# A change to a kernel

A Trainium2 kernel in raw Bass. Each change is traced through the code before it is run; then its result is given, and at the end why.

## The inputs

From the reference program:

~~~python
D_MODEL = 2048
BATCH = 1
SEQ = 256
DEPTH = 2
CHUNK = 64
N_MIXERS = 3
EPS = 1e-6
DA_HEAD_DIM = 128
DA_HEADS = D_MODEL // (2 * DA_HEAD_DIM)
DA_VALUE_DIM = 2 * DA_HEAD_DIM
Q_BLOCK = 128
S5_GROUP = 16
S5_GROUPS = D_MODEL // S5_GROUP
S5_STATE = 64
S5_DT_MIN = 0.001
S5_DT_MAX = 0.1
RET_QK_DIM = 256
RET_HEADS = D_MODEL // RET_QK_DIM
RET_V_DIM = 2 * RET_QK_DIM
ROPE_BASE = 10000.0
D_FF = 4 * D_MODEL
N_A = (DEPTH + N_MIXERS - 1) // N_MIXERS
N_B = (DEPTH + N_MIXERS - 2) // N_MIXERS
N_C = DEPTH // N_MIXERS
F32 = jnp.float32
DEPTH_2 = 1
FOX_HEAD_DIM = 128
FOX_WIDTH = D_MODEL // 2
FOX_HEADS = FOX_WIDTH // FOX_HEAD_DIM
RWKV_HEAD_DIM = 64
RWKV_WIDTH = D_MODEL // 2
RWKV_HEADS = RWKV_WIDTH // RWKV_HEAD_DIM
DECAY_LORA = max(32, int(round(D_MODEL ** 0.5 * 1.8 / 32)) * 32)
AAA_LORA = max(32, int(round(D_MODEL ** 0.5 * 1.8 / 32)) * 32)
RMS_EPS = 1e-6
GN_EPS = 64e-5
L2_EPS = 1e-12
FOX_COLS = sum(FOX_SIZES)
RWKV_COLS = sum(RWKV_SIZES)
def setup_inputs(seed=0):
    out = dict(first_inputs(seed))
    for name, value in second_inputs(seed + 1).items():
        if name != "x":
            out[name + "_2"] = value
    return out
def setup_inputs(seed=0):
    import zlib
    import numpy as np
    out = dict(_drawn_inputs(seed))
    spreads = {}
    factors = {'a_subln': 3.411,
     'b_a_re': 64.0,
     'b_a_im': 30.12,
     'b_log_dt': 36.576,
     'b_b_re': 41.192,
     'b_b_im': 44.288,
     'b_c_re': 42.984,
     'b_c_im': 45.912,
     'fox_forget_bias_2': 21.92,
     'rwkv_w2_2': 4.965,
     'rwkv_a0_2': 5.784,
     'rwkv_r_k_2': 3.746,
     'rwkv_ln_w_2': 4.389,
     'rwkv_ln_b_2': 8.0}
    for name, (base, spread) in spreads.items():
        noise = np.random.default_rng([zlib.crc32(name.encode()), seed]).standard_normal(out[name].shape)
        drawn = base * np.exp(spread * noise) if base else spread * noise
        out[name] = __import__('jax').numpy.asarray(drawn.astype(out[name].dtype))
    for name, factor in factors.items():
        out[name] = (out[name] * factor).astype(out[name].dtype)
    return out
~~~

## The kernel

This version passes the check below. Parts that the changes do not touch are left out, as marked.

~~~python
import math
from contextlib import ExitStack
import concourse.bass as bass
from concourse import mybir
F32 = mybir.dt.float32
F32R = mybir.dt.float32r
ALU = mybir.AluOpType
ACT = mybir.ActivationFunctionType
AX = mybir.AxisListType.X
P = 128
S = 256
MT = S // P
D = 2048
KT = D // P
NW = 512
UK = 2
UNITS = KT // UK
# ... lines 18 to 21 left out
SPLIT = 4
QT = D // NW
GROUPS = KT // 2
# ... lines 25 to 37 left out
R_HD = 64
R_HEADS = H1 // R_HD
# ... lines 40 to 45 left out
TC = 64
# ... lines 47 to 126 left out
def rwkv_steps():
# ... lines 128 to 141 left out
    for m in range(MT):
# ... lines 143 to 145 left out
        dve += [(name, m, k) for k in range(2) for name in ("gi", "x0", "xi")] + [("xt", m, k) for k in range(2)]
# ... lines 147 to 194 left out
def build(nc, I, out):
    with ExitStack() as ctx:
        def sb(name, shape, dt=F32):
            return ctx.enter_context(nc.sbuf_tensor(name, shape, dt))
        def sem(name):
            return ctx.enter_context(nc.semaphore(name))
        regions = {}
        def area(name, kib):
            base = (nc.sbuf_base + 31) // 32 * 32
            sb(name, [P, kib * 256])
            regions[name] = (base, kib * 1024)
        def at(region, offset_kib, name, shape, dt=F32):
            base, size = regions[region]
            nbytes = 4 * math.prod(shape[1:])
            assert offset_kib * 1024 + nbytes <= size, (name, offset_kib, nbytes, size)
            return nc.alloc_sbuf_tensor_at(name, shape, dt, offset=base + int(offset_kib * 1024))
        X = sb("X", [P, MT, D])
        raw = sb("raw", [P, RAW, UK, NW])
        wH = sb("wH", [P, SPLIT, UK, NW], F32R)
        wL = sb("wL", [P, SPLIT, UK, NW], F32R)
        area("stg", 8)
        area("low", 2)
        area("gain", 8)
        stg = at("stg", 0, "stgs", [P, 2, MT, NW])
        gain = at("gain", 0, "gains", [P, D])
# ... lines 220 to 227 stand in the diff
        gain2 = at("mix", 16, "gain2", [P, D])
        qT = at("hid", 0, "qT", [P, KT, S])
        kT = at("hid", 16, "kT", [P, KT, S])
        va = at("mix", 0, "va", [P, MT, D])
        oa = at("mix", 16, "oa", [P, MT, D])
        ms = at("mix", 32, "ms", [P, 2, 2, S])
        pd = at("mix", 36, "pd", [P, 2, S])
        pT = at("mix", 38, "pT", [P, 2, MT, P])
        osq = at("mix", 40, "osq", [P, DA_VD])
        subg = at("mix", 41, "subg", [P, DA_VD])
        lamv = at("mix", 42, "lamv", [P, 4, DA_HD])
        lamp = at("mix", 44, "lamp", [P, 2, DA_HD])
        sb_b = at("mix", 0, "sb_b", [P, 2, S5_P, S5_C])
        sb_bb = at("mix", 8, "sb_bb", [P, S5_C, 2, S5_P])
        sb_c = at("mix", 16, "sb_c", [P, 2, KT, 2, S5_P])
        sb_t = at("mix", 32, "sb_t", [P, S5_P, S5_C])
        sv = at("gain", 0, "sv", [P, 22, S5_P])
        pks = at("gain", 5.5, "pks", [P, 3, 2, S5_P])
        gA = at("mix", 0, "gA", [P, S5_C, 2, S5_P])
        sb_t2 = at("mix", 32, "sb_t2", [P, S5_C, S5_P])
        bT = at("mix", 16, "bT", [P, 2, KT, 2, S5_P])
        cT = at("mix", 36, "cT", [P, S5_PAIRS, 2, S5_C])
        bpad = at("mix", 0, "bpad", [P, S5_PAIRS, 2, 2, S5_C])
        FW = at("mix", 16, "FW", [P, S5_HP, 2, 5 * S5_C])
# ... lines 252 to 256 left out
        skT = at("gain", 5, "skT", [P, KT])
# ... lines 258 to 265 left out
        gt = at("xt", 0, "gt", [P, 3, 4, 2, S5_P])
        rt = at("xt", 6, "rt", [P, 4, 4, 2, S5_N])
        ft = at("xt", 14, "ft", [P, 3, 4, 2, S5_L * S5_C])
        ut = at("xt", 20, "ut", [P, 4, 4, S5_N])
        up = at("xt", 24, "up", [P, 2, 2 * P])
        dd = at("xt", 26, "dd", [P, 3, 4, S5_N])
# ... lines 272 to 274 left out
        zz = at("stg", 0, "zz", [P, 2, 2, 4, S5_N])
        xs = at("stg", 4, "xs", [P, 2, 2, 4, S5_N])
# ... lines 277 to 307 left out
        A4 = [at("xt", 8 + 16 * e, f"A4{e}", [P, 8, 4, TC]) for e in range(2)]
        XG = [at("stg", 4 * k, f"XG{k}", [P, 8, 2, TC]) for k in range(2)]
# ... lines 310 to 380 left out
        rs_by = small[:, 124:132].rearrange("p (m s) -> p m s", m=MT)
        rs4 = small[:, 132:136]
        ident = sb("ident", [P, P])
        dmask = sb("dmask", [P, P])
        acc = [[ctx.enter_context(nc.psum_tensor(f"acc{a}{m}", [P, NW], F32)) for m in range(MT)] for a in range(2)]
        tp = [ctx.enter_context(nc.psum_tensor(f"tp{b}", [P, 2, S], F32)) for b in range(2)]
        wk = [ctx.enter_context(nc.psum_tensor(f"wk{b}", [P, 2, S], F32)) for b in range(2)]
        raw_in = [sem(f"raw_in{j}") for j in range(RAW)]
        high_done = sem("high_done")
        split_done = sem("split_done")
        unit_used = sem("unit_used")
        acc_free = sem("acc_free")
        gain_first = [sem(f"gain_first{q}") for q in range(QT)]
        gain_spread = sem("gain_spread")
        ones_set = sem("ones_set")
        gain_in = sem("gain_in")
        x_in = [sem(f"x_in{q}") for q in range(QT)]
        ssum_done = sem("ssum_done")
        sumsq_done = sem("sumsq_done")
        std_done = sem("std_done")
        rstd_done = sem("rstd_done")
        scale_done = sem("scale_done")
        scale_own = sem("scale_own")
        x2_done = sem("x2_done")
        xn_done = sem("xn_done")
# ... lines 406 to 412 stand in the diff
        const_b = sem("const_b")
        mask_step = sem("mask_step")
        lam_in = sem("lam_in")
        lam_step = sem("lam_step")
        lam_exp = sem("lam_exp")
        d_pe, d_act, d_dve = sem("d_pe"), sem("d_act"), sem("d_dve")
        out_done = sem("out_done")
        s5_in = sem("s5_in")
        s5_act = sem("s5_act")
        s5_step = sem("s5_step")
        s5_pool = sem("s5_pool")
        s5_turn = sem("s5_turn")
        s5_back = sem("s5_back")
        s5_out = sem("s5_out")
        g_out = [sem(f"g_out{e}") for e in range(S5_L - 1)]
        s5_cin = sem("s5_cin")
        s5_bin = sem("s5_bin")
        powers_out = sem("powers_out")
        kernels_out = sem("kernels_out")
        phases_out = [sem("phases_out0"), sem("phases_out1")]
        powr_out = sem("powr_out")
        powr_in = sem("powr_in")
        rs_made = sem("rs_made")
        rs_summed = sem("rs_summed")
        rs_in = sem("rs_in")
# ... lines 438 to 466 left out
        block = ctx.enter_context(nc.Block())
        @block.sync
        def _(sp):
            t = Tally()
            def load(c, j, src, wide=False):
                sp.wait_ge(split_done, c * UNITS + (j + 1))
                dst = raw[:, j % RAW]
                if wide:
# ... lines 475 to 483 left out
            def stream_mlp(w1, w2):
# ... lines 485 to 487 left out
                with sp.Fori(0, FB) as b:
                    for c in range(4):
                        for j in range(UNITS):
                            load(b * 8 + (c0 + c), j, w1v[j % HALF][:, :, bass.ds(b * D + (2 * c + j // HALF) * S, S)], wide=True)
# ... lines 492 to 591 left out
        @block.gpsimd
        def _(pool):
# ... lines 594 to 657 left out
            def s5_tables():
# ... lines 659 to 676 left out
                wide = [P, S5_C // 4, S5_P]
                ar, ai = sv[:, 19].unsqueeze(1).broadcast_to(wide), sv[:, 12].unsqueeze(1).broadcast_to(wide)
# ... lines 679 to 800 left out
            def previous_tokens():
                for n in range(8):
                    par = 1 - n % 2
                    pool.wait_ge(acc_free, 2 * (SECOND_FILL + 8 + n) + 6)
                    pool.wait_ge(shift_out, 2 * n + 1)
                    pool.dma_start(prev[1:P], stg[0:P - 1, par]).then_inc(prev_in, 16)
                    pool.dma_start(prev[0:1, 1], stg[P - 1:P, par, 0]).then_inc(prev_in, 16)
# ... lines 808 to 849 left out
        @block.tensor
        def _(pe):
            t = Tally()
            def product(c, fill, par, aH, aL, mid=None, first=None, n=NW, between=None, slots=SLOTS):
                pe.wait_ge(acc_free, fill * 2 + 2)
                for j in range(UNITS):
                    if j == HALF and mid is not None:
                        mid()
                    if first is not None:
                        first(j)
                    if between is not None and j in slots:
                        between(slots.index(j))
                    pe.wait_ge(high_done, c * UNITS + (j + 1))
                    for u in range(UK):
                        k = j * UK + u
                        for m in range(MT):
                            rows, bank = slice(m * P, m * P + P), acc[par][m][:, 0:n]
                            nc.tensor.matmul(bank, aH[:, k, rows], wH[:, j % SPLIT, u, 0:n], start=k == 0, stop=False)
                            nc.tensor.matmul(bank, aL[:, k, rows], wH[:, j % SPLIT, u, 0:n], start=False, stop=False)
                    pe.wait_ge(split_done, c * UNITS + (j + 1 + RAW))
                    for u in range(UK):
                        k = j * UK + u
                        for m in range(MT):
                            rows, bank = slice(m * P, m * P + P), acc[par][m][:, 0:n]
                            last = nc.tensor.matmul(bank, aH[:, k, rows], wL[:, j % SPLIT, u, 0:n],
                                                    start=False, stop=k == KT - 1)
# ... lines 876 to 882 stand in the diff
                        wide = [w[:, j % SPLIT].rearrange("p u (a n) -> p (u a) n", a=2) for w in (wH, wL)]
                        if lead and j == 0:
                            pe.wait_ge(group_free, t.lead + 8)
                        if lead and j == 3:
                            pe.wait_ge(group_free, t.lead + 10)
                        pe.wait_ge(high_done, c * UNITS + (j + 1))
# ... lines 889 to 904 stand in the diff
                pe.wait_ge(group_free, n + 1)
                for src, dst in blocks:
                    last = nc.tensor.transpose(dst, src, ident[:])
                last.then_inc(group_done, 1)
            def turn_wide(src, ready=None):
                for g in range(GROUPS):
                    if ready:
                        ready(g)
                    n = t.group + g
                    turn(n, [(src[:, m, (2 * g + k) * P:(2 * g + k + 1) * P], tp[g % 2][:, k, m * P:m * P + P])
                             for k in range(2) for m in range(MT)])
                t.group += GROUPS
            def ready(n0):
                return lambda j: pe.wait_ge(group_free, n0 + j + 3)
            def turn_stg(n, par):
                for g in range(2):
                    turn(n + g, [(stg[:, par, m, (2 * g + k) * P:(2 * g + k + 1) * P],
                                  tp[g][:, k, m * P:m * P + P]) for k in range(2) for m in range(MT)])
            def norm_turn():
                n0 = t.group
                turn_wide(xn, lambda g: pe.wait_ge(xn_done, MT * (QT * t.norm + g // 2 + 1)))
                t.norm += 1
                return ready(n0)
            def lead_turn(q):
                pe.wait_ge(xn_done, MT * (QT * (t.norm - 1) + q + 1))
# ... lines 930 to 945 left out
            def mlp(after=None, tail=False):
                c0, f0, q0 = t.chunk, t.fill, t.square
                def block_of(b, lead=False, after=None, tail=False):
                    for c in range(4):
                        hidden(b * 8 + (c0 + c), b * 12 + (f0 + 2 * c), lead=lead and c == 0)
                        if after:
                            after(c)
                    for c in range(4):
                        product(b * 8 + (c0 + 4 + c), b * 12 + (f0 + 8 + c), c % 2, hH, hL,
                                mid=lead_mid(c - 1) if c and tail else None,
                                first=(lambda j: pe.wait_ge(hid_low, b * 8 + (q0 + j + 1))) if c == 0 else None)
# ... lines 957 to 971 left out
            def warm(n):
                for _ in range(n):
                    nc.tensor.matmul(acc[1][0][:, 0:P], ones[:], ones[:], start=True, stop=True)
# ... lines 975 to 989 left out
            c0, f0, g0 = t.chunk, t.fill, t.group
            def qk_turns(w, kind):
                c = 3 * w + kind
                pe.wait_ge(acc_free, 2 * (f0 + c) + 6)
# ... lines 994 to 1013 left out
            def sums(i):
                h, qt = i // 2, i % 2
                pe.wait_ge(acc_free, 4 + 2 * (f0 + 3 * (h // 2) + 3))
# ... lines 1017 to 1047 left out
            for c in range(12):
                product(c0 + c, f0 + c, c % 2, xH, xL, first=first_input if c == 0 else None,
# ... lines 1050 to 1059 left out
            product(c0 + 12, f0 + 12, 0, hH, hL, first=last_heads)
# ... lines 1061 to 1064 left out
            for c in range(13, 16):
                product(c0 + c, f0 + c, c % 2, hH, hL, mid=lead_mid(c - 13))
# ... lines 1067 to 1102 left out
            def awake(n):
                for _ in range(n):
                    nc.tensor.matmul(acc[0][0][:, 0:P], ones[:], ones[:], start=True, stop=True)
            t.norm += 1
            pe.wait_ge(acc_free, 2 * t.fill + 2)
            awake(15)
            pe.wait_ge(acc_free, 2 * t.fill + 4)
# ... lines 1110 to 1119 left out
            def inputs_of(b):
# ... lines 1121 to 1123 left out
                for h in range(2):
                    if h:
                        pe.wait_ge(s_pe, SPE["u0", b])
                    for e in range(2):
                        x = 2 * h + e
                        last = nc.tensor.transpose(acc[1][0][:, x * S5_N:(x + 1) * S5_N], up[quad[h], b % 2, e * P:(e + 1) * P],
# ... lines 1130 to 1143 left out
            def outputs_of(b):
# ... lines 1145 to 1148 left out
                for e in range(2):
                    for h in range(2):
                        x = 2 * h + e
                        for g in range(2):
                            o = acc[0][g][quad[h], e * 64:(e + 1) * 64]
# ... lines 1154 to 1157 left out
            def mixed_turn(j):
                pe.wait_ge(s_act, SACT["e", 2 * j + 1, 1])
                pe.wait_ge(group_free, n0 + j + 2)
                bank = acc[1][1][:].rearrange("p (a s) -> p a s", a=2)
# ... lines 1162 to 1169 left out
            def first_unit(j):
# ... lines 1171 to 1181 left out
                for u in range(UK):
                    k = GLU_FIRST[j] * UK + u
                    for m in range(MT):
                        rows = slice(m * P, m * P + P)
                        last = nc.tensor.matmul(banks[m], hH[:, k, rows], wL[:, j % SPLIT, u], start=False, stop=k == KT - 1)
# ... lines 1187 to 1212 left out
            c0, f0, g0 = t.chunk, t.fill, t.group
            def stg_turn(c):
                def mid():
                    pe.wait_ge(acc_free, 2 * (f0 + c) + 6)
# ... lines 1217 to 1247 left out
            for c in range(9):
                if c == 6:
                    pe.wait_ge(f_act, FACT["lo", 1])
                product(c0 + c, f0 + c - (c > 5), c % 2, xH, xL, mid=mid_of(c), first=lead_first if c == 0 else None,
# ... lines 1252 to 1287 left out
            for k in range(8):
                product(t.chunk + k, t.fill + k, (k + 1) % 2, xH, xL, between=lambda i: slot(3 * k + i))
# ... lines 1290 to 1294 left out
            B = [acc[0][0], acc[0][1], acc[1][0], acc[1][1]]
# ... lines 1296 to 1352 left out
            for k in range(8):
                product(t.chunk + k, t.fill + k, (k + 1) % 2, xH, xL, between=lambda i: prep_slot(3 * k + i))
# ... lines 1355 to 1364 left out
            pe.wait_ge(acc_free, 2 * t.fill + 4)
            half = [slice(0, TC), slice(TC, P)]
# ... lines 1367 to 1370 left out
            place = lambda p, c, lv: half[1 - c] if p % 2 and lv in (2, 4) else half[c]
            for m in range(MT):
                for j in range(4):
# ... lines 1374 to 1382 left out
                    for pp in range(2):
                        for v in range(2):
                            for e, c in quads:
                                p = 2 * j + pp
                                o = B[b0 + e][half[c], (2 * pp + v) * P:(2 * pp + v + 1) * P]
                                last = nc.tensor.matmul(o, bkT[m][half[e], p, v, half[c]], kkrT[m][half[e], p, :, half[c]],
# ... lines 1389 to 1391 left out
                for p in range(R_PAIRS):
                    for e, c in quads:
                        last = nc.tensor.matmul(B[2 * e][half[c], p * TC:(p + 1) * TC], kkrT[m][half[e], p, 0, half[c]],
                                                bkT[m][half[e], p, 0, half[c]], start=True, stop=True)
                RPE.mark(r_pe, last, "L", m)
                wait(name_dve=("A", m, 3, 1))
                for h in range(R_HEADS):
                    for c in range(2):
                        last = nc.tensor.matmul(B[6 + h // 8][half[c], (h % 8) * TC:(h % 8 + 1) * TC], A4[h // 8][half[c], h % 8, 2],
                                                vr[half[c], m, head(h)], start=True, stop=True)
# ... lines 1402 to 1429 left out
                for name, b0 in (("U", 0), ("W", 2)):
                    for h in heads:
                        for c in range(2):
                            src = kkh[m][half[c], head(h)] if name == "U" else AV[half[c], h]
                            last = nc.tensor.matmul(B[b0 + nat(h) // 8][half[c], (nat(h) % 8) * TC:(nat(h) % 8 + 1) * TC],
                                                    XG[h // 8][half[c], h % 8, 0], src, start=True, stop=True)
                    RPE.mark(r_pe, last, name, m)
                wait(("U", m, 1))
                for p in range(R_PAIRS):
                    for c, e in quads:
                        cols = slice(p * P + 64 * e, p * P + 64 * e + 64)
                        last = nc.tensor.matmul(B[c][half[e], p * TC:(p + 1) * TC], nU[m][half[c], cols], bt[m][half[c], cols],
                                                start=True, stop=True)
                RPE.mark(r_pe, last, "M", m)
                for p in range(R_PAIRS):
                    for c, e in quads:
                        cols = slice(p * P + 64 * e, p * P + 64 * e + 64)
                        last = nc.tensor.matmul(B[4 + c][half[e], p * TC:(p + 1) * TC], nU[m][half[c], cols], A4[e][half[c], p, 1],
# ... lines 1448 to 1450 left out
                for p in range(R_PAIRS):
                    for c, e in quads:
                        cols = slice(p * P + 64 * e, p * P + 64 * e + 64)
                        nc.tensor.matmul(B[2 + c][half[e], p * TC:(p + 1) * TC], kr[half[c], m, cols], vr[half[c], m, cols],
                                         start=True, stop=False)
                    for c, e in quads:
                        cols = slice(p * P + 64 * e, p * P + 64 * e + 64)
                        last = nc.tensor.matmul(B[2 + c][half[e], p * TC:(p + 1) * TC], bt[m][half[c], cols], nW[half[c], cols],
                                                start=False, stop=True)
                RPE.mark(r_pe, last, "N", m)
                for h in heads:
                    cols = slice((nat(h) % 8) * TC, (nat(h) % 8 + 1) * TC)
                    for c in range(2):
                        nc.tensor.matmul(B[6 + nat(h) // 8][half[c], cols], A4[h // 8][half[c], h % 8, 1], nW[half[c], head(h)],
                                         start=True, stop=False)
                    for c in range(2):
                        last = nc.tensor.matmul(B[6 + nat(h) // 8][half[c], cols], A4[h // 8][half[c], h % 8, 3], vr[half[c], m, head(h)],
                                                start=False, stop=True)
                RPE.mark(r_pe, last, "Y", m)
                for c in range(2):
# ... lines 1471 to 1476 left out
                    for p in range(R_PAIRS):
                        for e in range(2):
                            last = nc.tensor.matmul(B[c][half[e], p * TC:(p + 1) * TC], MM[half[e], c, p], ST[half[e], c, p],
# ... lines 1480 to 1482 left out
                    for p in range(R_PAIRS):
                        for e in range(2):
                            last = nc.tensor.matmul(B[4 + e][half[c], p * TC:(p + 1) * TC], kkrT[m][half[e], p, 1, half[c]], ST[half[e], c, p],
# ... lines 1486 to 1490 left out
            c0, f0, g0 = t.chunk, t.fill, t.group + 4
# ... lines 1492 to 1494 left out
            for c in range(4):
                for j in range(UNITS):
                    par = j // HALF
                    if j % HALF == 0:
                        pe.wait_ge(acc_free, (f0 + 2 * c + par) * 2 + 2)
# ... lines 1500 to 1509 left out
                    for u in range(UK):
                        k = j * UK + u
                        for m in range(MT):
                            rows, bank = slice(m * P, m * P + P), acc[par][m][:]
                            nc.tensor.matmul(bank, xH[:, k, rows], wH[:, j % SPLIT, u], start=k % 8 == 0, stop=False)
                            nc.tensor.matmul(bank, xL[:, k, rows], wH[:, j % SPLIT, u], start=False, stop=False)
                    pe.wait_ge(split_done, (c0 + c) * UNITS + (j + 1 + RAW))
                    for u in range(UK):
                        k = j * UK + u
                        for m in range(MT):
                            rows, bank = slice(m * P, m * P + P), acc[par][m][:]
                            last = nc.tensor.matmul(bank, xH[:, k, rows], wL[:, j % SPLIT, u], start=False, stop=k % 8 == 7)
# ... lines 1522 to 1532 left out
            def last_high(j, m):
                for u in range(UK):
                    k, rows = j * UK + u, slice(m * P, m * P + P)
                    nc.tensor.matmul(acc[1][m][:], hH[:, k, rows], wH[:, j % SPLIT, u], start=k == 0, stop=False)
                    nc.tensor.matmul(acc[1][m][:], hL[:, k, rows], wH[:, j % SPLIT, u], start=False, stop=False)
            def last_low(j, m):
                for u in range(UK):
                    k, rows = j * UK + u, slice(m * P, m * P + P)
                    last = nc.tensor.matmul(acc[1][m][:], hH[:, k, rows], wL[:, j % SPLIT, u], start=False, stop=k == KT - 1)
                return last
            c = t.chunk + 3
            pe.wait_ge(acc_free, (t.fill + 3) * 2 + 2)
# ... lines 1545 to 1559 left out
        @block.scalar
        def _(act):
            t = Tally()
            def split(c, half, small=False, units=None):
                for j in units or range(half * HALF, half * HALF + HALF):
# ... lines 1565 to 1568 left out
                    nc.scalar.copy(wH[:, j % SPLIT, :, 0:n], raw[:, j % RAW, :, 0:n]).then_inc(high_done, 1)
# ... lines 1570 to 1613 left out
            def high(n, nh, bank, dst):
                act.wait_ge(group_done, n + 1)
                nc.scalar.copy(dst, tp[bank][:]).then_inc(group_high, 1)
# ... lines 1617 to 1633 left out
            def added(q):
                act.wait_ge(acc_free, t.x_ready - MT * (QT - 1 - q))
            def lead_begins():
                t.lead = t.group
                t.group += GROUPS
                t.norm += 1
            def lead_high(q):
                for g in (2 * q, 2 * q + 1):
                    high(t.lead + g, None, g % 2, xH[:, 2 * g:2 * g + 2])
            def lead_square(q, count=1):
                if q == QT - 1:
                    nc.scalar.activation(small[:, 103 + t.norm:104 + t.norm], eps, ACT.Sqrt)
                if q:
                    act.wait_ge(sumsq_done, MT * (QT * (t.norm - 1) + q))
                for m in range(MT):
                    nc.scalar.activation(wk[m][:].rearrange("p a s -> p (a s)"), X[:, m, q * NW:(q + 1) * NW], ACT.Square,
                                         accum_out=ssq[:, m, q:q + 1]).then_inc(sumsq_done, 1)
            def lead_root():
                act.wait_ge(ssum_done, t.norm)
                nc.scalar.activation(std, ss, ACT.Sqrt, bias=eps, scale=1.0 / D).then_inc(std_done, 1)
            def lead_ends(ready, n=2):
                split(t.chunk, 1, units=range(4, 4 + n))
                lead_high(3)
                split(t.chunk, 1, units=range(4 + n, 8))
                ready(3)
                lead_square(3)
                lead_root()
            def mlp(after=None, ready=added, tail=False):
                lead_ends(ready, 1)
# ... lines 1663 to 1683 stand in the diff
                            lead_high(c - 5)
                        last = after and b == FB - 1 and c == 7
# ... lines 1686 to 1692 stand in the diff
                if after:
                    for b in range(1, FB):
                        block_of(b, after=lambda c: after(8 * b + c))
                else:
                    with act.Fori(1, FB - 1 if tail else FB) as b:
                        block_of(b)
                t.chunk += 8 * FB
                t.fill += 12 * FB
                t.square += 8 * FB
                t.x_ready = 4 + 2 * t.fill
                if tail:
                    lead_begins()
                    block_of(FB - 1, tail=True)
            act.dma_start(gain[0:1, 0:NW], I["norm_mix"][0:1, 0:NW]).then_inc(gain_first[0], 16)
            act.wait_ge(const_b, 3)
            act.dma_start(lamv[:], I["a_lambda"].rearrange("o a d -> o (a d)").broadcast_to([P, 4 * DA_HD])).then_inc(lam_in, 16)
            act.dma_start(subg[:], I["a_subln"].broadcast_to([P, DA_VD])).then_inc(lam_in, 16)
            lead_begins()
            lead_high(0)
            split(0, 0, units=(0,))
            for q in range(1, QT):
                split(0, 0, units=(q,))
                lead_high(q)
            g0 = t.group
# ... lines 1717 to 1726 left out
            def qk_turned(w, kind):
                for g in range(2):
# ... lines 1729 to 1731 left out
                    nc.scalar.copy(dst[:, k:k + 2], tp[g][:]).then_inc(group_free, 1)
            def qkv_out(c):
# ... lines 1734 to 1737 left out
                for m in range(MT):
                    dst = stg[:, c % 2, m]
# ... lines 1740 to 1743 left out
                    nc.scalar.activation(dst, acc[c % 2][m][:], ACT.Copy, scale=rstd[:, m:m + 1]).then_inc(acc_free, 1)
# ... lines 1745 to 1751 left out
            def turned_probs(i):
# ... lines 1753 to 1756 left out
                nc.scalar.copy(pT[:, i % 2].rearrange("p k q -> p (k q)")[:, 0:nk], tp[i % 2][:, 0, 0:nk]).then_inc(group_free, 1)
            def outs(i):
# ... lines 1759 to 1761 left out
                DACT.mark(d_act, nc.scalar.copy(o, tp[i % 2][:, 1]), "out", i)
# ... lines 1763 to 1823 left out
            def s5_square(q, f):
                act.wait_ge(acc_free, 2 * (f + q) + 6)
# ... lines 1826 to 1837 left out
            nc.scalar.copy(rs4, tp[0][:, 0, 0:S5_L]).then_inc(rs_in, 1)
# ... lines 1839 to 1852 left out
            def turned_inputs(b):
# ... lines 1854 to 1856 left out
                SACT.mark(s_act, nc.scalar.copy(ut[:, b % 4].rearrange("p x n -> p (x n)"), acc[1][0][:, 0:4 * S5_N]), "t", b)
# ... lines 1858 to 1868 left out
            def gelus(b):
# ... lines 1870 to 1877 left out
                for g in range(2):
                    y = acc[0][g][:, 0:P].rearrange("p (e s c) -> p s e c", e=2, s=S5_L)
                    SACT.mark(s_act, nc.scalar.activation(o[:, :, :, g], y, ACT.Gelu_apprx_tanh), "e", b, g)
            permuted(0)
            for k in range(S5_B + 5):
# ... lines 1883 to 1893 left out
                if k >= 6 and k % 2 == 0:
                    j = (k - 6) // 2
                    act.wait_ge(group_done, n0 + j + 1)
                    nc.scalar.copy(hH[:, j:j + 9:8].rearrange("p k (n s) -> p k s n", s=S5_L),
                                   acc[1][1][:].rearrange("p (k s n) -> p k s n", k=2, s=S5_L)).then_inc(group_high, 1)
# ... lines 1899 to 1902 left out
            c0, f0 = t.chunk, t.fill
# ... lines 1904 to 1910 left out
            def gate(c):
# ... lines 1912 to 1916 left out
                for m in range(MT):
                    bank = acc[0][m][:] if c else tp[m][:].rearrange("p a s -> p (a s)")
                    nc.scalar.activation(stg[:, (c // 2) % 2, m], bank, ACT.Sigmoid).then_inc(acc_free, 1)
# ... lines 1920 to 1933 left out
            c0, f0, g0 = t.chunk, t.fill, t.group
# ... lines 1935 to 1944 left out
            def small_out():
                act.wait_ge(f_pe, FPE["lT",])
                FACT.mark(f_act, nc.scalar.copy(lT[0:LORA], tp[0][0:LORA]), "lT")
                FACT.mark(f_act, nc.scalar.activation(nct[0:F_HEADS], tp[1][0:F_HEADS, 0], ACT.Copy, scale=-1.0 / F_SCALE), "nc")
            def second_turned(c):
                if c < 4:
                    for g in range(2):
# ... lines 1952 to 1954 left out
                        nc.scalar.copy(dst[:, k:k + 2], tp[g][:]).then_inc(group_free, 1)
# ... lines 1956 to 1959 left out
            def second_out(c):
# ... lines 1961 to 1963 left out
                for m in range(MT):
                    r = rboth[:, m:m + 1]
                    src = acc[c % 2][m][:]
                    if c < 4 or 9 <= c < 17:
                        dst = stg[:, c % 2, m]
                    elif 5 <= c < 9:
                        dst = (fv if c < 7 else fz)[:, m, ((c - 1) % 2) * NW:((c - 1) % 2 + 1) * NW]
                    elif c > 16:
                        dst = stg[:, c % 2, m]
# ... lines 1973 to 1981 left out
                    elif c > 16:
                        nc.scalar.activation(dst, src, ACT.Sigmoid, scale=r).then_inc(acc_free, 1)
                    else:
                        nc.scalar.activation(dst, src, ACT.Copy, scale=r).then_inc(acc_free, 1)
                if c > 16:
                    n = c - 17
                    act.wait_ge(acc_free, 2 * (f0 + 16 + n) + 6)
                    act.dma_start(gates[n // 4][:, :, (n % 4) * NW:(n % 4 + 1) * NW], stg[:, c % 2]).then_inc(gate_out[c % 2], 16)
# ... lines 1990 to 1997 left out
            def fox_turned(i):
                nk = (i % 2 + 1) * P
                act.wait_ge(f_pe, FPE["ft", i])
                FACT.mark(f_act, nc.scalar.copy(fpT[:, i % 2].rearrange("p k q -> p (k q)")[:, 0:nk], tp[i % 2][:, 0, 0:nk]), "ft", i)
            def fox_out(i):
                h, qt = i // 2, i % 2
                act.wait_ge(f_pe, FPE["fv", i])
                FACT.mark(f_act, nc.scalar.copy(fo[:, qt, h * F_HD:(h + 1) * F_HD], tp[i % 2][:, 1, 0:F_HD]), "fv", i)
# ... lines 2006 to 2022 left out
            B = [acc[0][0], acc[0][1], acc[1][0], acc[1][1]]
# ... lines 2024 to 2028 left out
            def prep_slot(p):
                if p == 2:
                    RACT.mark(r_act, nc.scalar.copy(decayR[:], decay[:]), "decay")
# ... lines 2032 to 2038 left out
                if s == 1:
# ... lines 2040 to 2047 left out
                    RACT.mark(r_act, nc.scalar.copy(sgH[m][:], sg[m][:]), "sgH", m)
# ... lines 2049 to 2060 left out
                if s in (7, 9):
                    if s == 7:
                        act.wait_ge(r_dve, RDVE["bt", m])
                    for i in range(2 * s - 14, 2 * s - 10):
                        dst = (bkT if i < 4 else kkrT)[m][:, 4 * (i % 2):4 * (i % 2) + 4, (i // 2) % 2]
                        act.wait_ge(r_pe, RPE["T", m, i])
                        RACT.mark(r_act, nc.scalar.copy(dst, C[i % 4].rearrange("p (a t) -> p a t", a=4)), "T", m, i)
            slot_chunks(prep_slot, lambda k: second_out(17 + k))
            t.fill += 24
            def high_half(k0):
                for g in range(4):
                    high(t.group + g, None, g % 2, xH[:, k0 + 2 * g:k0 + 2 * g + 2])
# ... lines 2073 to 2077 left out
            for m in range(MT):
                act.wait_ge(r_pe, RPE["AV", m])
                for e in range(2):
                    RACT.mark(r_act, nc.scalar.copy(AV[:, 8 * e:8 * e + 8].rearrange("p a s -> p (a s)"), B[6 + e]), "AV", m, e)
                for lv in range(1, LEVELS + 2):
                    for k in range(2):
                        act.wait_ge(r_pe, RPE["H", m, lv, k])
                        for i in range(2):
                            x, b = XG[k].rearrange("p (a i) v t -> p a i v t", i=2)[:, :, i], B[4 + 2 * k + i]
                            if 1 < lv < LEVELS:
                                h = nc.scalar.copy(x.rearrange("p a v t -> p a (v t)"), b.rearrange("p (a w) -> p a w", a=4))
                            else:
                                h = nc.scalar.copy(x[:, :, 1 if lv == 1 else 0], b[:, 0:4 * TC].rearrange("p (a t) -> p a t", a=4))
# ... lines 2091 to 2098 left out
                for c in range(2):
                    RACT.mark(r_act, nc.scalar.copy(MM[:, c].rearrange("p a s -> p (a s)"), B[c]), "M", m, c)
                act.wait_ge(r_pe, RPE["Y", m])
                for q in range(2):
                    RACT.mark(r_act, nc.scalar.copy(yy[m][:, q * NW:(q + 1) * NW], B[6 + q]), "Y", m, q)
# ... lines 2104 to 2140 left out
            for m in range(MT):
                act.wait_ge(acc_free, t.x_ready - 1 + m)
# ... lines 2143 to 2151 left out
        @block.vector
        def _(dve):
            t = Tally()
            def split(c, half, small=False, units=None):
                for j in units or range(half * HALF, half * HALF + HALF):
# ... lines 2157 to 2208 left out
            def low_of(g):
                low(t.high + g, g % 2, xH[:, 2 * g:2 * g + 2], xL[:, 2 * g:2 * g + 2])
# ... lines 2211 to 2220 left out
            def lead_gain(q, g=gain, fill=None, glu=None):
                cols = slice(q * NW, (q + 1) * NW)
                for m in range(MT):
                    if fill is not None:
                        dve.wait_ge(acc_free, 2 * fill + 5 + m)
# ... lines 2226 to 2228 left out
            def lead_low(q):
                for g in (2 * q, 2 * q + 1):
                    low(t.lead_high + g, g % 2, xH[:, 2 * g:2 * g + 2], xL[:, 2 * g:2 * g + 2])
# ... lines 2232 to 2242 left out
            def add_scaled(c, par, cols):
                done(c)
                for m in range(MT):
                    x = X[:, m, cols]
                    nc.vector.scalar_tensor_tensor(x, acc[par][m][:], rstd_sq[:, m:m + 1], x, ALU.mult, ALU.add).then_inc(acc_free, 1)
# ... lines 2248 to 2250 left out
                dve.wait_ge(std_done, t.norm + 1)
                nc.vector.reciprocal(rstd, std).then_inc(rstd_done, 1)
                dve.wait_ge(rstd_done, t.norm + 1)
                dve.wait_ge(gain_in, 32)
                for q in order:
                    cols = slice(q * NW, (q + 1) * NW)
                    for m in range(MT):
                        nc.vector.scalar_tensor_tensor(xn[:, m, cols], X[:, m, cols], rstd[:, m:m + 1], gain[:, cols],
                                                       ALU.mult, ALU.mult).then_inc(xn_done, 1)
                t.norm += 1
            def add_to_x(c, par, cols):
                done(c)
                for m in range(MT):
                    nc.vector.tensor_tensor(X[:, m, cols], X[:, m, cols], acc[par][m][:], ALU.add).then_inc(acc_free, 1)
            def mlp(after=None, tail=None):
                lead_ends(1)
                nc.vector.tensor_tensor(rstd_sq, rstd, rstd, ALU.mult).then_inc(scale_own, 1)
                t.scale += 1
                dve.wait_ge(scale_own, t.scale)
                c0, f0, q0 = t.chunk, t.fill, t.square
                def block_of(b, after=None, entry=False, tail=None):
                    def low_of(h):
                        dve.wait_ge(hid_high, b * 8 + (q0 + h + 1))
                        nc.vector.tensor_tensor(hL[:, 2 * h:2 * h + 2], stg[:, h % 2, :, 0:S],
# ... lines 2275 to 2283 stand in the diff
                        if 1 <= c <= 4:
                            low_of(2 * c - 1)
                        if c < 4:
                            squared(2 * c)
                        if tail and c >= 5:
                            lead_low(c - 5)
                        last = after and b == FB - 1 and c == 7
                        split(b * 8 + (c0 + c + 1), 0, units=(0, 1, 2) if last else None)
                        if c < 4:
                            low_of(2 * c)
                            squared(2 * c + 1)
                        else:
                            add_scaled(b * 8 + (c0 + c), c % 2, slice((c - 4) * NW, (c - 3) * NW))
                            if tail:
                                if c == 4:
                                    tail()
                                lead_gain(c - 4, gain2, fill=b * 12 + (f0 + 4 + c))
                        if after:
                            after(c)
                block_of(0, after, entry=True)
                if after:
                    for b in range(1, FB):
                        block_of(b, after=lambda c: after(8 * b + c))
                else:
# ... lines 2308 to 2316 left out
            nc.vector.sem_inc(acc_free, 4)
# ... lines 2318 to 2450 left out
            def factors():
# ... lines 2452 to 2462 left out
                for o, op, p0, q0 in ((15, ALU.add, (11, 0), (12, 1)), (16, ALU.subtract, (12, 0), (11, 1))):
                    link(nc.vector.tensor_tensor(sv[:, 17], sv[:, p0[0]], sv[:, p0[1]], ALU.mult))
                    link(nc.vector.tensor_tensor(sv[:, 18], sv[:, q0[0]], sv[:, q0[1]], ALU.mult))
# ... lines 2466 to 2476 left out
            def input_matrices(n):
                wide = [P, S5_P, S5_C]
                cr, ci = sv[:, 15].unsqueeze(2).broadcast_to(wide), sv[:, 16].unsqueeze(2).broadcast_to(wide)
# ... lines 2480 to 2488 left out
            def phases():
                dve.wait_ge(s5_turn, 1)
                for g in range(2):
                    half = slice(64 * g, 64 * g + 64)
                    src = wk[0][half].rearrange("p a s -> p (a s)")[:, 0:3 * P].rearrange("p (v s g) -> p v s g", v=3, g=2)
                    nc.vector.tensor_copy(srs[half], src[:, :, :, g]).then_inc(s5_back, 1)
            def turned_matrices(b, dst, sign):
                for g in range(2):
                    half = slice(64 * g, 64 * g + 64)
                    src = wk[b % 2][half].rearrange("p a s -> p (a s)").rearrange("p (s g c) -> p s g c", g=2, c=S5_C)
                    nc.vector.tensor_scalar(dst(half, (b % 4) * 16, b // 4, g), src[:, :, g], sign if b >= 4 else 1.0,
                                            None, ALU.mult).then_inc(s5_back, 1)
            def output_matrices(b):
                dve.wait_ge(s5_turn, b + 2)
                turned_matrices(b, lambda half, s0, r, g: cT[half, s0:s0 + 16, r], -1.0)
            def input_matrices_turned(b):
                dve.wait_ge(s5_pool, S5_HIGH if b < 4 else S5_CLEAR)
                dve.wait_ge(s5_turn, b + 10)
                turned_matrices(half_order[b], lambda half, s0, r, g: bpad[half, s0:s0 + 16, r, g], 1.0)
# ... lines 2508 to 2581 left out
            wide = [P, MT, S5_L]
            nc.vector.tensor_tensor(rs_by, rstd.unsqueeze(2).broadcast_to(wide), every4.unsqueeze(1).broadcast_to(wide),
# ... lines 2584 to 2622 left out
            for k in range(S5_B + 5):
# ... lines 2624 to 2628 left out
                if k >= 6 and k % 2 == 0:
# ... lines 2630 to 2632 left out
                    nc.vector.tensor_tensor(tokens(hL), acc[1][1][:].rearrange("p (k s n) -> p k s n", k=2, s=S5_L),
# ... lines 2634 to 2640 left out
            c0, f0 = t.chunk, t.fill
# ... lines 2642 to 2644 left out
            def glu(c):
# ... lines 2646 to 2648 left out
                for m in range(MT):
                    g = stg[:, (c // 2) % 2, m]
                    cols = slice((c // 2) * NW, (c // 2 + 1) * NW)
                    dve.wait_ge(acc_free, 2 * (f0 + c - 1) + 6 + m)
                    nc.vector.tensor_tensor(g, g, acc[1][m][:], ALU.mult).then_inc(acc_free, 1)
                    dve.wait_ge(acc_free, 2 * (f0 + c) + 4 + m + 1)
# ... lines 2655 to 2677 left out
            c0, f0 = t.chunk, t.fill
# ... lines 2679 to 2705 left out
            def shift_mix(n):
# ... lines 2707 to 2713 left out
                nc.vector.tensor_tensor(o, prev[:], stg[:, c % 2], ALU.subtract).then_inc(shift_mul, 1)
# ... lines 2715 to 2719 left out
                nc.vector.tensor_tensor(o, o, stg[:, c % 2], ALU.add).then_inc(shift_out, 2)
# ... lines 2721 to 2770 left out
            B = [acc[0][0], acc[0][1], acc[1][0], acc[1][1]]
            B = [b[:] for b in B] + C
            hd = lambda t: t.rearrange("p (h n) -> p h n", n=R_HD)
            wide = lambda t: t.unsqueeze(2).broadcast_to([P, R_HEADS, R_HD])
# ... lines 2775 to 2791 left out
            def keys_scaled(m):
# ... lines 2793 to 2798 left out
                step(TT(hd(kk[:]), hd(kk[:]), wide(rsm[:, 2]), ALU.mult), "kk", m)
# ... lines 2800 to 2858 left out
            def low_half(k0, parts=range(4)):
                for g in parts:
                    low(t.high + g, g % 2, xH[:, k0 + 2 * g:k0 + 2 * g + 2], xL[:, k0 + 2 * g:k0 + 2 * g + 2])
# ... lines 2862 to 2869 left out
            def end_centre(m):
                y = yy[m]
                own("nm", m)
                step(TT(hd(y[:]), hd(y[:]), wide(rsm[:, 3]), ALU.add), "yc", m)
# ... lines 2874 to 2880 left out
            def end_gated(m):
                y = yy[m]
                own("vs", m)
                step(TT(hd(y2[:]), hd(vr[:, m]), wide(rsm[:, 8 + m]), ALU.mult), "bv", m)
# ... lines 2885 to 2887 left out
                step(TT(hd(y[:]), hd(y[:]), wide(rsm[:, 7]), ALU.mult), "yn", m)
# ... lines 2889 to 2897 left out
            def gate_ahead():
                step(TT(hd(y2[:]), hd(vr[:, 1]), wide(rsm[:, 9]), ALU.mult), "bv", 1)
# ... lines 2900 to 2904 left out
            def end_last():
# ... lines 2906 to 2909 left out
                step(TT(hd(y[:]), hd(y[:]), wide(rsm[:, 7]), ALU.mult), "yn", 1)
# ... lines 2911 to 2915 left out
            for m in range(MT):
# ... lines 2917 to 2938 left out
                for k in range(2):
                    own("gi", m, k)
                    step(TT(XG[k][:, :, 0], A4[k][:, :, 0], over(level[:, 1, 0:TC]), ALU.mult), "xt", m, k)
# ... lines 2942 to 2989 left out
            c0, f0, h0 = t.chunk, t.fill, t.high
# ... lines 2991 to 2994 left out
            def gated(c, g):
                dve.wait_ge(unit_used, (c0 + c) * UNITS + ((g + 1) * HALF + SPLIT))
                dve.wait_ge(gates_in[c % 2], 32 * (c // 2 + 1))
                for m in range(MT):
                    v = gg[:, c % 2, g, m]
                    TT(v, v, acc[g][m][:], ALU.mult).then_inc(acc_free, 1)
            def mixed(c):
# ... lines 3002 to 3004 left out
                dve.wait_ge(acc_free, 2 * (f0 + 2 * c) + 8)
                for m in range(MT):
                    TT(stg[:, c % 2, m], gg[:, c % 2, 0, m], gg[:, c % 2, 1, m], ALU.add).then_inc(mix_done, 1)
# ... lines 3008 to 3029 left out
            for m in range(MT):
                dve.wait_ge(last_done, m + 1)
                nc.vector.tensor_tensor(X[:, m, cols], X[:, m, cols], acc[1][m][:], ALU.add).then_inc(acc_free, 1)
                dve.wait_ge(acc_free, 2 * (t.fill + 3) + 5 + m)
# ... lines 3034 to 3063 left out
~~~

## The check

Each version is built for the chip and then run in the instruction-level simulator with its race detector on. The run must end, and the outputs must be finite and agree with the reference within bounds. A version can fail by a data race, a semaphore race, a deadlock, NaN or inf, wrong values, a read of memory that it has not written, or a refusal by the build. The simulator fills memory that was never written with NaN and refuses most reads of bytes that still belong to an earlier tile.

## Change 1, to the kernel above

~~~diff
--- before.py
+++ after.py
@@ -220,8 +220,8 @@
         area("xt", 32)
         area("hid", 32)
         area("mix", 48)
-        xH = at("xt", 0, "xH", [P, KT, S], F32R)
-        xL = at("xt", 16, "xL", [P, KT, S], F32R)
+        xHL = at("xt", 0, "xHL", [P, 2, KT, S], F32R)
+        xH, xL = xHL[:, 0], xHL[:, 1]
         hH = at("hid", 0, "hH", [P, KT, S], F32R)
         hL = at("hid", 16, "hL", [P, KT, S], F32R)
         xn = at("mix", 0, "xn", [P, MT, D])
@@ -406,7 +406,8 @@
         group_done = sem("group_done")
         group_high = sem("group_high")
         group_free = sem("group_free")
-        relu_done = sem("relu_done")
+        low_term = sem("low_term")
+        square_done = sem("square_done")
         hid_high = sem("hid_high")
         hid_low = sem("hid_low")
         const_a = sem("const_a")
@@ -876,7 +877,6 @@
                     last.then_inc(unit_used, 1)
             def hidden(c, fill, lead=False):
                 for half in range(2):
-                    tile = [acc[half][m][:, 0:S] for m in range(MT)]
                     pe.wait_ge(acc_free, (fill + half) * 2 + 2)
                     for i in range(HALF):
                         j = half * HALF + i
@@ -889,16 +889,15 @@
                         for u in range(2 * UK):
                             k = 2 * UK * i + u
                             for m in range(MT):
-                                block = wide[0][:, u, m * P:(m + 1) * P]
-                                nc.tensor.matmul(tile[m], block, xH[:, k], start=k == 0, stop=False)
-                                nc.tensor.matmul(tile[m], block, xL[:, k], start=False, stop=False)
+                                nc.tensor.matmul(acc[half][m][:], wide[0][:, u, m * P:(m + 1) * P], xHL[:, :, k],
+                                                 start=k == 0, stop=False)
                         if lead and j == 1:
                             lead_turn(3)
                         pe.wait_ge(split_done, c * UNITS + (j + 1 + RAW))
                         for u in range(2 * UK):
                             k = 2 * UK * i + u
                             for m in range(MT):
-                                last = nc.tensor.matmul(tile[m], wide[1][:, u, m * P:(m + 1) * P], xH[:, k],
+                                last = nc.tensor.matmul(acc[half][m][:, 0:S], wide[1][:, u, m * P:(m + 1) * P], xH[:, k],
                                                         start=False, stop=k == KT - 1)
                         last.then_inc(unit_used, 1)
             def turn(n, blocks):
@@ -1663,21 +1662,21 @@
                 c0, f0, q0 = t.chunk, t.fill, t.square
                 def block_of(b, after=None, entry=False, tail=False):
                     def high_of(h):
-                        act.wait_ge(acc_free, b * 24 + (2 * (f0 + h) + 6))
+                        act.wait_ge(square_done, b * 8 + (q0 + h + 1))
                         nc.scalar.copy(hH[:, 2 * h:2 * h + 2], stg[:, h % 2, :, 0:S]).then_inc(hid_high, 1)
-                    def rectified(h):
+                    def low_terms(h):
                         act.wait_ge(unit_used, (b * 8 + (c0 + h // 2)) * UNITS + (h % 2 * HALF + HALF + SPLIT))
                         if h >= 2:
                             act.wait_ge(hid_low, b * 8 + (q0 + h - 1))
                         for m in range(MT):
-                            nc.scalar.activation(stg[:, h % 2, m, 0:S], acc[h % 2][m][:, 0:S], ACT.Relu).then_inc(relu_done, 1)
+                            nc.scalar.copy(stg[:, h % 2, m, 0:S], acc[h % 2][m][:, S:2 * S]).then_inc(low_term, 1)
                     for c in range(8):
                         if c or not entry:
                             split(b * 8 + (c0 + c), 1)
                         if 1 <= c <= 4:
                             high_of(2 * c - 1)
                         if c < 4:
-                            rectified(2 * c)
+                            low_terms(2 * c)
                         if tail and c >= 5:
                             added(c - 5)
                             lead_square(c - 5)
@@ -1686,7 +1685,7 @@
                         split(b * 8 + (c0 + c + 1), 0, units=(0, 1, 2) if last else None)
                         if c < 4:
                             high_of(2 * c)
-                            rectified(2 * c + 1)
+                            low_terms(2 * c + 1)
                         if after:
                             after(c)
                 block_of(0, after, entry=True)
@@ -2275,9 +2274,12 @@
                                                 hH[:, 2 * h:2 * h + 2].bitcast(F32), ALU.subtract).then_inc(hid_low, 1)
                     def squared(h):
                         for m in range(MT):
-                            dve.wait_ge(relu_done, b * 16 + (2 * (q0 + h) + m + 1))
+                            dve.wait_ge(low_term, b * 16 + (2 * (q0 + h) + m + 1))
                             r = stg[:, h % 2, m, 0:S]
-                            nc.vector.tensor_tensor(r, r, acc[h % 2][m][:, 0:S], ALU.mult).then_inc(acc_free, 1)
+                            nc.vector.tensor_tensor(r, r, acc[h % 2][m][:, 0:S], ALU.add).then_inc(acc_free, 1)
+                        dve.wait_ge(acc_free, b * 24 + (2 * (f0 + h) + 6))
+                        r = stg[:, h % 2, :, 0:S]
+                        nc.vector.scalar_tensor_tensor(r, r, 0.0, r, ALU.max, ALU.mult).then_inc(square_done, 1)
                     for c in range(8):
                         if c or not entry:
                             split(b * 8 + (c0 + c), 1)
~~~

### Trace

1. Hunks in order.
 - Allocation: `xH` and `xL` become views of `xHL` [P, 2, KT, S] F32R at "xt" offset 0.
 - Semaphores: `relu_done` goes; `low_term` and `square_done` arrive.
 - `hidden`: two 256-column wH matmuls become one 512-column matmul over the whole bank `acc[half][m]`. The wL matmul still writes columns 0:S.
 - Scalar engine: `rectified` becomes `low_terms`, a copy of columns S:2S into `stg[:, h % 2, m, 0:S]`. `high_of` waits `square_done` instead of `acc_free`.
 - Vector engine: `squared` adds columns 0:S to stg, waits on `acc_free`, then does max-and-multiply in place over both m.

2. Does the joint tile cover the same bytes? It takes 4·2·16·256 = 32768 bytes, exactly the 32 KiB of "xt", so the assert in `at` holds with equality. `xHL[:, 0]` is bytes 0–16383 and `xHL[:, 1]` is 16384–32767, the old offsets 0 and 16 KiB. The printed uses only index further: `xH[:, 2 * g:2 * g + 2]`, `xH[:, k, rows]`. Indexing an existing access pattern already occurs with `wide[0][:, u, ...]` and with `B = [b[:] for b in B] + C`. Nothing printed needs a tensor handle there.

3. Is the new matmul legal? The moving operand `xHL[:, :, k]` has dims partition, 2 (step 16·256 = 4096 elements) and 256 (step 1), giving 512 columns. The Trainium skill on TensorE gives a moving limit of 128×512 for all dtypes, and one output fits one bank of 512 fp32. The output is written as [P, 512] against [P, 2, 256]. The state code already passes a [64, 2, 64] operand, `kkrT[m][half[e], p, :, half[c]]`, into a flat 128-column output `B[b0 + e][half[c], (2 * pp + v) * P:...]`, so that shape pairing is accepted. Stationary and moving are both F32R.

4. Is the accumulation right? For half 0, i = 0, u = 0: k = 0, so start is set on bank `acc[0][0]`, and then on `acc[0][1]`, a different bank. All 512 columns are overwritten and their bits set. The remaining wH trips run k = 1..15 (i = 3, u = 3 gives 2·2·3+3 = 15) and add to all columns. The wL matmuls come after their unit's wH matmuls, with start=False on columns 0:S, and add where bits are set. Columns 0:S end as wH·xH + wL·xH, and S:2S as wH·xL. Their sum is the three terms of the old tile.

5. Columns S:2S never receive a matmul with stop=True. Does that matter? The PSUM page of the Trainium skill says `last_mm` behaves as 0x0 and has no observable effect, and that a synchronised read of a partial sum is allowed. The next fill begins with start=True and clears the whole bank, so nothing stale is added.

6. Is xL ready when the joint read occurs? Previously xL of the same k was read by the very next matmul, after the same waits. In the lead case, j = 0 waits `group_free` at `t.lead + 8`; `turn(n)` needs n + 1, so the count is offset by 2 and six groups (k 0–11) are freed, covering j = 0, 1, 2. At j = 3, `t.lead + 10` covers all eight groups. The body of `low` is left out; these waits are textually the ones that served the old xL read, and the new matmul sits after them in the same place.

7. Who else could hold columns S:2S of the accumulators when `hidden` writes them? The wait `(fill + half) * 2 + 2` asks that fill−2, the previous user of that bank pair, be drained. The old start already struck the whole bank's bits. Within the block, the users of these banks are `hidden` and `product`, the latter using all 512 columns under the same counts, so widening meets no new occupant in the printed lines.

8. Can the scalar copy meet PE or vector accesses in one bank? The scalar engine waits `unit_used` at `(c0 + h // 2) * UNITS + (h % 2 * HALF + HALF + SPLIT)`, the count of the last unit of that half: for h = 0, four units past the initial offset, and for h = 7, chunk 3 with all eight. The increment is attached to the last wL matmul, so both banks are complete. The vector add for m waits `low_term` at `b*16 + 2*(q0+h) + m + 1`: h = 0 gives 1, 2 above the base and h = 7 gives 15, 16. So copy m finishes before add m opens that bank, while copy 1 beside add 0 touches another bank. `acc_free` comes from the add, after both reads of that bank; the next PE fill therefore follows both.

9. Are the semaphore values exact? Per block `low_term` rises 16 and `square_done` 8, with q0 advancing 8·FB per call, matching `b * 16` and `b * 8`. The `acc_free` wait in `squared` is 2·(f0+h)+6 + 24b. The initial 4 plus two per completed fill gives 4 + 2(f+1) = 2f + 6 after fill f, with f = f0 + h + 12b. Later increments come from this same queue, after the wait, so the value cannot be met early. At h = 0, b = 0 it includes all earlier increments and both adds.

10. Is the new in-place pair ordered? The adds carry `acc_free` on completion and the vector queue waits for it before `scalar_tensor_tensor(r, r, 0.0, r, ALU.max, ALU.mult)`, so the same-engine read-after-write is closed by a semaphore. The result is max(r,0)·r, the old relu(r)·r. Both inputs are the same SBUF tile, hence the same quadrant; the pattern is [P, 2, 256], and output equals input exactly rather than partially overlapping. The argument order matches the passing `add_scaled` call, here with an immediate.

11. What went with the removed scalar wait on `acc_free`? `square_done` fires after an instruction that itself waited for that count, so `high_of` is ordered after at least as much as before. `low_of` follows through `hid_high`, and `low_terms(h)` for h ≥ 2 waits `hid_low` at q0+h−1, which is `low_of(h−2)`. For h = 0, 1 of a later block, the `unit_used` wait follows products that waited `hid_low` for all eight halves.

12. Could it lock? In iteration c the scalar order is `high_of(2c−1)`, `low_terms(2c)`, split, `high_of(2c)`, `low_terms(2c+1)`. The vector order is `low_of(2c−1)`, `squared(2c)`, split, `low_of(2c)`, `squared(2c+1)`. Each wait names something earlier in the other list: `high_of(2c)` needs `squared(2c)`, which needs `low_terms(2c)`. At c = 4, `high_of(7)` needs `squared(7)` from c = 3. No cycle appears.

13. Weighing: no printed line leaves a fault. The riskiest new access is the scalar read of columns S:2S beside the vector read of the same bank, closed by `dve.wait_ge(low_term, ...)` before each add. Residual doubt is the never-stopped column half and any hidden remaining use of `relu_done`. The forecast is that the version will pass.

Verdict before the run: it passes the check (chance of passing: 88 in 100).

### Result

The version passed the check. It also gave the right result on a Trainium2 chip.

## Why change 1 passed

A near version read memory that it had not written, or went out of bounds:

~~~text
RuntimeError: Attempt to read data for sbuf tensor xHL_53 (id: 20) accessed memory that's potentially conflicting with
  - xH_51 (line 210, 
~~~

From that version to this one:

~~~diff
--- before.py
+++ after.py
@@ -221,7 +221,6 @@
         area("hid", 32)
         area("mix", 48)
-        xH = at("xt", 0, "xH", [P, KT, S], F32R)
-        xL = at("xt", 16, "xL", [P, KT, S], F32R)
         xHL = at("xt", 0, "xHL", [P, 2, KT, S], F32R)
+        xH, xL = xHL[:, 0], xHL[:, 1]
         hH = at("hid", 0, "hH", [P, KT, S], F32R)
         hL = at("hid", 16, "hL", [P, KT, S], F32R)
~~~

The place most easily broken is the ownership of the bytes that the joint matmul reads. It takes `xHL[:, :, k]`, while the halves are written under the names `xH` and `xL`, for instance by `high(t.lead + g, None, g % 2, xH[:, 2 * g:2 * g + 2])`.

The line that keeps this right is `xH, xL = xHL[:, 0], xHL[:, 1]`: those writes go to `xHL` itself, so its bytes are written under that name before the read.

The near version declared `xH` and `xL` as separate tensors with `at("xt", 0, ...)` and `at("xt", 16, ...)`, and `xHL` as a third over the same 32 KiB. Its addresses were the same. The message says that a read of `xHL_53` met memory "potentially conflicting with" `xH_51`: the bytes still belonged to `xH`. The matmul is the likely reader, since the message does not name the instruction.

The deciding rule, that a read is refused while bytes belong to another tensor, comes from the check and the message, not from a skill page. The arithmetic holds too: wH·xL lands in columns S:2S and is added back before the squaring. Whether the near version would give right values on the chip is not run.

The trace in hindsight. The forecast was right, but the trace did not name the risk that the near version met. Steps 1 and 2 decided that part: step 1 called `xH` and `xL` views, and step 2 checked bytes, 4·2·16·256 = 32768, and indexing. Neither asked under which tensor's name the bytes are written before the joint read. Step 13 ranked the bank sharing as riskiest instead.

Steps 4 and 10 close the arithmetic; steps 8 and 9 recount correctly. Step 6 rests on the left-out body of `low`, as it says. The pass settles the check's side of step 13's two doubts, the column half without a stop flag and a hidden use of `relu_done`; the right chip result supports the first.

To carry over. When a change reads two existing buffers through one joint tensor, check that the buffers' writers use views of that tensor; separately declared tensors at the same addresses do not hand over the bytes in this check.
